# A change to a kernel

A Trainium2 kernel in raw Bass. Each change is traced through the code before it is run; then its result is given, and at the end why.

## The inputs

From the reference program:

~~~python
D_MODEL = 2048
BATCH = 1
SEQ = 256
DEPTH = 1
DEC_BATCH = 8
DEC_SEQ = 4
PAST_LEN = 2048
PAGE_SIZE = 128
MIX_A = D_MODEL // 2
MIX_B = D_MODEL - MIX_A
A_HEAD = 64
A_HEADS = MIX_A // A_HEAD
A_DECAY_RANK = 64
A_ICL_RANK = 64
A_GATE_RANK = 128
A_GN_EPS = A_HEAD * 1e-5
B_HEADS = 4
B_DV = MIX_B // B_HEADS
B_DQK = B_DV // 2
B_CONV = 4
B_CHUNK = 64
PEER_HEADS = 8
PEER_NKEYS = 128
PEER_NEXP = PEER_NKEYS * PEER_NKEYS
PEER_DKEY = 256
PEER_TOPK = 16
PEER_BLOCK = 128
NORM_EPS = 1e-6
A_SHIFT_COLS = 3 * MIX_A + A_DECAY_RANK + A_ICL_RANK + A_GATE_RANK
B_QK_COLS = 2 * B_HEADS * B_DQK
B_REST_COLS = 2 * MIX_B + 2 * B_HEADS
N_IN = A_SHIFT_COLS + B_QK_COLS + B_REST_COLS
A_SPLITS = (MIX_A, 2 * MIX_A, 3 * MIX_A, 3 * MIX_A + A_DECAY_RANK, 3 * MIX_A + A_DECAY_RANK + A_ICL_RANK)
B_SPLITS = (MIX_B, 2 * MIX_B, 2 * MIX_B + B_HEADS)
kernel_name = 'hybrid_rwkv7_mlstm_peer_step'
~~~

The reference program's inputs, by name, type and shape:

~~~text
x_prompt: float32 [1, 256, 2048]
x_sample: float32 [8, 4, 2048]
c_prompt: float32 [1, 2048]
c_sample: float32 [8, 2048]
state_rwkv_shift: float32 [1, 8, 3328]
state_rwkv_wkv: float32 [1, 8, 16, 64, 64]
state_mlstm_conv: float32 [1, 8, 3, 1024]
state_mlstm_C: float32 [1, 8, 4, 128, 256]
state_mlstm_n: float32 [1, 8, 4, 128]
state_mlstm_m: float32 [1, 8, 4]
w_ada: float32 [1, 2048, 12288]
b_ada: float32 [1, 12288]
norm_mix_g: float32 [1, 2048]
w_in: float32 [1, 2048, 6408]
a_mu: float32 [1, 3328]
a_w0: float32 [1, 1024]
a_w2: float32 [1, 64, 1024]
a_a0: float32 [1, 1024]
a_a2: float32 [1, 64, 1024]
a_g2: float32 [1, 128, 1024]
a_kk: float32 [1, 1024]
a_ka: float32 [1, 1024]
a_rk: float32 [1, 16, 64]
a_lnw: float32 [1, 1024]
a_lnb: float32 [1, 1024]
b_conv_w: float32 [1, 4, 1024]
b_conv_b: float32 [1, 1024]
b_ig_bias: float32 [1, 4]
b_fg_bias: float32 [1, 4]
b_norm_g: float32 [1, 1024]
w_out: float32 [1, 2048, 2048]
norm_ffn_g: float32 [1, 2048]
peer_wq: float32 [1, 2048, 2048]
peer_keys: float32 [1, 2, 8, 128, 128]
peer_u: float32 [1, 16384, 2048]
peer_v: float32 [1, 16384, 2048]
w_ada_final: float32 [2048, 4096]
b_ada_final: float32 [4096]
norm_final_g: float32 [2048]
~~~

## The kernel

This version passes the check below. Parts that the changes do not touch are left out, as marked.

~~~python
import math
from contextlib import ExitStack
import numpy as np
import concourse.bass as bass
from concourse import mybir
F32 = mybir.dt.float32
F32R = mybir.dt.float32r
U32 = mybir.dt.uint32
ALU = mybir.AluOpType
ACT = mybir.ActivationFunctionType
AX = mybir.AxisListType
P = 128
D = 2048
KT = D // P
TP, NB, TS = 256, 8, 4
SM = NB * TS
N = TP + SM
NS = NB + 1
MIX = D // 2
MT = MIX // P
# ... lines 21 to 23 left out
BH, DQK, DV = 4, 128, 256
CONV = 4
L = 64
CH = TP // L
PAIRS = CH // 2
HG = 8
PH, NK, TOPK = 8, 128, 16
NEG = -3.0e38
# ... lines 32 to 42 left out
PRM, PRM_N = columns([
# ... lines 44 to 57 left out
M_AUX = M_SILC + KT * 32
M_ADAS = M_AUX + (AUX_N + 7) // 8 * 8
M_YMIX = M_ADAS + D
M_H = M_YMIX + KT * N
M_Q = M_H + KT * N
# ... lines 63 to 80 left out
def constants():
# ... lines 82 to 118 left out
    comp = np.zeros((P, 38))
# ... lines 120 to 130 left out
class Chain:
    def __init__(self, eng, sem):
        self.eng, self.sem, self.n = eng, sem, 0
    def link(self, ins):
        self.n = self.n + 1
        ins.then_inc(self.sem, 1)
        self.eng.wait_ge(self.sem, self.n)
def build(nc, T):
    ctx = ExitStack()
    with ctx:
        kept = ctx.enter_context(nc.sbuf_tensor("kept", [P, M_BASE], F32))
        staged = ctx.enter_context(nc.sbuf_tensor("staged", [P, ARENA - M_BASE], F32))
        ps = [ctx.enter_context(nc.psum_tensor(f"bank{i}", [P, 512], F32)) for i in range(8)]
        sems = {}
        def S(name):
            if name not in sems:
                sems[name] = ctx.enter_context(nc.semaphore(name))
            return sems[name]
# ... lines 149 to 155 left out
        def cst0(name, rows=P):
            return words(M_CST0 + CST0[name][0], CST0[name][1], rows=rows)
        def cst1(name, *dims, rows=P):
            return words(M_CST1 + CST1[name][0], *(dims or (CST1[name][1],)), rows=rows)
        def prm(name, i=None, n=1, rows=P, first=0):
            at, size = PRM[name]
            return words(M_PRM + at + (i or 0), n if i is not None else size, rows=rows, first=first)
        def aux(name, *dims, rows=P):
            return words(M_AUX + AUX[name][0], *(dims or (AUX[name][1],)), rows=rows)
        def over(v, axis, n):
            v = v.unsqueeze(axis)
            return v.broadcast_to([n if i == axis else d for i, d in enumerate(v.shape)])
# ... lines 168 to 233 left out
        ar = words(M_Q, MT, 2, N)
# ... lines 235 to 238 left out
        kk = words(m1, MT, N)
        sig = words(M_H, MT, N)
        lg = words(M_H + MT * N, MT, N)
        flat = MT * N
        sigf, lgf, kdf, kf, vf = (words(a, flat) for a in (M_H, M_H + flat, b0 + flat, za, za + flat))
        sq = ar[:, :, 1, :]
        headed = words(M_AUX, N, rows=64, first=64)
# ... lines 246 to 253 left out
        cen = words(m3, 2, MT, CH)
# ... lines 255 to 345 left out
        def samp(v):
            names = " ".join("xyz"[:len(v.shape) - 2])
            return v[..., TP:N].rearrange(f"p {names} (b t) -> p {names} b t", t=TS)
# ... lines 349 to 386 left out
        HEAD_ORDER = (0, 4, 1, 5, 2, 6, 3, 7)
        def head_bank(f):
            return 2 * (f // 4) + f % 2
# ... lines 390 to 394 left out
        def head_rows(f, n=8):
            return slice(64 + 32 * (f // 4), 64 + 32 * (f // 4) + n)
# ... lines 397 to 536 left out
        def _(pool):
# ... lines 538 to 541 left out
            def store_c(h):
                pool.wait_ge(S("upd_used"), (h + 1) * NS)
                pool.dma_start(T["c_s"][h], cring[:, h % 2]).then_inc(S(f"c_stored{h % 2}"), 16)
                pool.dma_start(T["c_p"][h], c_out[:, h % 2]).then_inc(S(f"cp_stored{h % 2}"), 16)
            def lo(n, i=0):
                for at, c in enumerate(half_order(n)):
                    cols = slice(c * D // 2, (c + 1) * D // 2)
                    pool.wait_ge(S("hi_ready"), i * 8 + (2 * dense_index(n) + at + 1))
                    pool.tensor_tensor(ring_lo[:, n % RING_SLOTS, cols], ring[n % RING_SLOTS][:, cols],
                                       hi_slot(n)[:, cols].bitcast(F32), ALU.subtract).then_inc(S("lo_ready"), 1)
# ... lines 552 to 559 left out
            for h in range(BH):
# ... lines 561 to 565 left out
                if h == 1:
                    pool.dma_start(T["m_all"], mo).then_inc(S("small_stored"), 16)
                    pool.dma_start(T["conv_all"], cvo).then_inc(S("small_stored"), 16)
                    pool.dma_start(T["shift_all"], sho).then_inc(S("small_stored"), 16)
# ... lines 570 to 576 left out
            for p in range(PAIRS):
# ... lines 578 to 581 left out
                pool.tensor_copy(Tt, over(cst1("eye"), 1, AH)).then_inc(S("eye_set"), 1)
# ... lines 583 to 593 left out
                if p == 0:
                    pool.wait_ge(S("rk_made"), 2)
                    pool.tensor_tensor(k, k, over(prm("rk"), 2, N), ALU.mult).then_inc(S("rk_ready"), 1)
# ... lines 597 to 602 left out
            pool.tensor_tensor(vm, over(vtok_s2, 2, NB), over(over(cst1("seq"), 1, 4), 3, AHD), ALU.mult).then_inc(S("vm_ready"), 1)
# ... lines 604 to 609 left out
            def pool_low(kt):
                pool.wait_ge(S("act_hi"), h2_high(kt))
                pool.tensor_tensor(h2_lo[:, kt, 0:TP], h2[:, kt, 0:TP], h2_hi[:, kt, 0:TP].bitcast(F32),
                                   ALU.subtract).then_inc(S("pool_split"), 1)
# ... lines 614 to 641 left out
            pool.tensor_tensor(samp(yn), samp(yn), over(mods[:, SH_F, :, 1:], 3, TS), ALU.add).then_inc(S("y_done"), 1)
# ... lines 643 to 647 left out
        def _(pe):
            def matmul(out, lhsT, rhs, start=True, stop=True):
                return pe.matmul(out, lhsT, rhs, start=start, stop=stop)
            def turn(out, in_):
                return pe.transpose(out, in_, ident[0:in_.shape[0], 0:in_.shape[0]])
            def norm_sum(sq, first, bank, parts, step=0):
                for kt in range(parts):
                    if kt == 0 or step:
                        pe.wait_ge(S("squares"), first + kt * step)
# ... lines 657 to 696 left out
            def early_turn(i):
                pe.wait_ge(S("ada_copied"), i + 9)
                matmul(ps[7][:, bass.ds(i * (4 * NS), 4 * NS)], early_row, cst1("fold")).then_inc(S("ada_turned"), 1)
# ... lines 700 to 703 left out
            def dense(n, hi, lo, i, bank, split=None, middle=None):
                w_hi, w_lo = hi_slot(n), ring_lo[:, n % RING_SLOTS]
                rows = [*range(MT, KT), *range(MT)] if split == "y" else [*range(KT)]
# ... lines 707 to 737 left out
            def shift_turn(b):
# ... lines 739 to 741 left out
                matmul(ps[3][:, b * 4 * NS:(b + 1) * 4 * NS], adas[:, b * P:(b + 1) * P], cst1("fold")
                       ).then_inc(S("ada_turned"), 1)
            def gate_part(b):
                pe.wait_ge(S("act_split"), SPLIT_BASE["h"] + 5 * (b + 1))
                for kt in range(4 * b, 4 * b + 4):
                    for e, (w, a) in enumerate(((wg_hi, h_hi), (wg_hi, h_lo), (wg_lo, h_hi))):
# ... lines 748 to 770 left out
            def row_spread(u):
                q, h = u // BH, u % BH
                matmul(ps[2 + u % 6][:, 0:N], cst1("sel", BH, P, rows=BH)[:, h, :],
# ... lines 774 to 783 left out
            for h in range(BH):
                mm = matmul(ps[0][:, h * SM:(h + 1) * SM], cst1("sel", BH, P, rows=BH)[:, h, :], row["wi"][:, 0:SM])
            for q, name in enumerate(("g", "ws")):
# ... lines 787 to 798 left out
            for u, (what, b, g) in enumerate(fills):
# ... lines 800 to 822 left out
            def update(h, u, bank):
                pe.wait_ge(S("upd_used"), h * NS + (u - 3 if u >= 4 else 0))
                matmul(ps[bank][:, 0:DV], kwm[QUAD[u % 4], u // 4, :], vtok_s[QUAD[u % 4], h, 0:DV]).then_inc(S("upd_ready"), 1)
            for h in range(BH):
# ... lines 827 to 830 left out
                mm.then_inc(S("num_ready"), 1)
# ... lines 832 to 834 left out
                for half in (2, 0, 1):
                    def vt(b, rows=P):
                        if half == 2:
                            return ones[0:rows, :]
                        src = vtok[:, b, h] if b < 2 else vtok_s[0:rows, h]
# ... lines 840 to 844 left out
                    if half == 2:
                        matmul(out[:, TP:N], ones, qw[:, 1, :], False, True).then_inc(S("num_ready"), 1)
                pe.wait_ge(S("head_taken"), 2 * h + 1)
                for half in range(2):
                    mm = matmul(ps[1 + half][:, TP:N], past[:, half * P:(half + 1) * P], cst1("seye"), False, True)
                mm.then_inc(S("num_ready"), 1)
                if h + 1 < BH:
                    scores(h + 1)
                pe.wait_ge(S("kwm_ready"), h + 1)
                for u in range(4):
                    update(h, u, 4 + u)
                pe.wait_ge(S("head_taken"), 2 * h + 2)
                for i in range(2):
                    mm = matmul(ps[3][:, 0:N], ones, hsq[:, i, :], i == 0, i == 1)
                mm.then_inc(S("ms_ready"), 1)
                for u in range(4, NB):
                    update(h, u, u)
                pe.wait_ge(S("upd_used"), h * NS + 5)
                out = ps[4][:, 0:DV + 1]
                matmul(out, ktok[:, 0, h, :], vtok[:, 0, h, :], True, False)
# ... lines 865 to 870 stand in the diff
            for f in range(MT):
                for q, w in enumerate((aux("w2"), aux("a2"))):
# ... lines 873 to 883 stand in the diff
            for i, f in enumerate(HEAD_ORDER):
                if i >= 4:
                    pe.wait_ge(S("kk_done"), i - 3)
                matmul(ps[head_bank(f)][:, 0:N], cst1("sel")[head_rows(f), (f % 4) * P:(f % 4 + 1) * P],
                       words(M_AUX, N, rows=8, first=head_rows(f).start)).then_inc(S("head_spread"), 1)
            ada_more(4)
            pe.wait_ge(S("kk_done"), MT)
            pe.wait_ge(S("ops_ready"), 1)
            for p in range(PAIRS):
                pt = slice(p * P, (p + 1) * P)
                ct = [slice((2 * p + j) * L, (2 * p + j + 1) * L) for j in range(2)]
                def grams(q, src):
                    for fh in range(2):
                        for f in range(4 * fh, 4 * fh + 4):
                            for hp in range(2):
                                for j in range(2):
                                    mm = matmul(ps[2 * fh + hp][PART[j], (f % 4) * P:(f % 4 + 1) * P],
                                                src[PART[hp], f, ct[j]], ar[PART[hp], f, :, ct[j]])
# ... lines 902 to 922 left out
                tokens(3, ar[:, :, 0, :])
# ... lines 924 to 932 left out
                def times(bank, q, lhsT, rhs):
                    for h in range(8 * q, 8 * q + 8):
                        for j in range(2):
                            mm = matmul(ps[bank][PART[j], (h % 8) * L:(h % 8 + 1) * L], lhsT[PART[j], h, :], rhs[PART[j], h, :])
# ... lines 937 to 996 left out
                for f in range(MT):
                    for hp in range(2):
                        h = 2 * f + hp
                        for j in range(2):
                            out = ps[4 + j][PART[hp], f * L:(f + 1) * L]
                            matmul(out, PU[PART[j], h, 1, :], G[PART[j], h, 1, :], f == 0, False)
                        for j in range(2):
                            out = ps[4 + j][PART[hp], f * L:(f + 1) * L]
# ... lines 1005 to 1007 left out
                for j in range(2):
# ... lines 1009 to 1019 left out
                    for f in range(MT):
                        for hp in range(2):
                            mm = matmul(ps[4 + j][PART[hp], f * L:(f + 1) * L], Sc[c % 2][PART[hp], f, :],
# ... lines 1023 to 1133 left out
            for f in range(MT):
                pe.wait_ge(S("ysq_ready"), f + 1)
                one = 6 - 2 * (f % 4)
                mm = matmul(ps[2][head_rows(f, 32), 0:N], cst1("comp")[:, one:one + 32], ysq_mix[:, f, :], f % 4 == 0, f % 4 == 3)
            mm.then_inc(S("head_sum"), 1)
# ... lines 1139 to 1144 left out
            def spread(i):
# ... lines 1146 to 1148 left out
                matmul(ps[SPREAD_BANKS[i % 2]][:, 0:N], cst1("sel")[head_rows(f), (f % 4) * P:(f % 4 + 1) * P],
                       words(M_AUX, N, rows=8, first=head_rows(f).start)).then_inc(S("head_spread"), 1)
# ... lines 1151 to 1154 left out
            pe.wait_ge(S("head_inverse"), 2)
# ... lines 1156 to 1269 left out
        def _(act):
            chain = Chain(act, S("act_step"))
            eps = prm("eps", 0)
            def activate(out, in_, func, **kw):
                return act.activation(out, in_, func, **kw)
            def copy(out, in_):
                return act.activation(out, in_, ACT.Copy)
            def root(out, in_, scale, bias):
                return act.activation(out, in_, ACT.Sqrt, bias=bias, scale=scale)
            def norm_root(roots, c, bank):
                act.wait_ge(S("square_sum"), c)
                root(roots[:, 0, :], ps[bank][:, 0:N], 1.0 / D, eps).then_inc(S("norm_root"), 1)
# ... lines 1282 to 1298 left out
            def early_take(i, first):
                act.wait_ge(S("early_used"), i * 4 + 4 * (first + 1))
                act.wait_ge(S("ada_turned"), i + (first + 5))
# ... lines 1302 to 1310 left out
            act.dma_start(words(M_PRM, PRM_N), T["prm"]).then_inc(S("const_in"), 16)
            act.dma_start(words(M_CST0, CST0_N), T["cst0"]).then_inc(S("const_in"), 16)
            act.dma_start(words(M_CST1, CST1_N), T["cst1"]).then_inc(S("const_in"), 16)
            for half in range(2):
                act.dma_start(xT[:, half * 8:(half + 1) * 8], T["x"][:, half * 8:(half + 1) * 8]).then_inc(S("const_in"), 16)
            for name, src, dst in (("n0", T["n0"], aux("n0")), ("m0", T["m0"], aux("m0", rows=BH)),
# ... lines 1317 to 1321 left out
            activate(csig, craw, ACT.Sigmoid).then_inc(S("cond_sig"), 1)
            act.wait_ge(S("const_in"), 80)
            for kt in range(KT):
                ins = activate(xsq[:, kt, :], xT[:, kt, :], ACT.Square)
            ins.then_inc(S("squares"), 1)
# ... lines 1327 to 1331 left out
            for b in range(4):
# ... lines 1333 to 1342 left out
                for kt in range(4 * b, 4 * b + 4):
                    activate(h_hi[:, kt, 0:TP], hT[:, kt, 0:TP], ACT.Identity, bias=mods[:, SH_A, kt, 0:1]
# ... lines 1345 to 1351 left out
            with act.Fori(0, 2) as i:
                for j in range(4):
# ... lines 1354 to 1359 left out
                    copy(zqs[:, j % 2, :, 3:7], ps[j % 2][:, TP:N].rearrange("p (b t) -> p b t", t=TS)).then_inc(S("z_free"), 1)
# ... lines 1361 to 1363 left out
                    activate(conv[:, 1, 0:TP + 56], conv[:, 0, 0:TP + 56], ACT.Sigmoid).then_inc(S("sig_ready"), 1)
# ... lines 1365 to 1371 left out
            with act.Fori(0, 2) as i:
                for j in range(4):
# ... lines 1374 to 1377 left out
                    activate(ymix[:, bass.ds(i * 4 + (MT + j), 1)].rearrange("p o n -> p (o n)"), ps[j % 2][:, 0:N],
                             ACT.Sigmoid).then_inc(S("z_free"), 1)
            act.wait_ge(S("exp_arg"), 1)
            chain.link(activate(row["t"], row["t"], ACT.Exp, scale=-1.0))
            activate(row["t"], row["t"], ACT.Ln, bias=ones[0:BH, 0:1]).then_inc(S("exp_done"), 1)
            act.wait_ge(S("exp_arg"), 2)
            activate(row["em"], row["m"], ACT.Exp, scale=-1.0)
            activate(row["ws"], row["ws"], ACT.Exp)
            activate(row["wi"][:, 0:SM], row["wi"][:, 0:SM], ACT.Exp).then_inc(S("exp_done"), 1)
            zxs = zx[:, :, TP + 1:ZXW].rearrange("p s (b t) -> p s b t", t=5)
            shift0 = aux("shift", AT, NB)
            def take_z(i, j, n):
# ... lines 1390 to 1394 left out
                copy(zxs[:, j % 2, :, 1:5], ps[j % 2][:, TP:N].rearrange("p (b t) -> p b t", t=TS)).then_inc(S("z_free"), 1)
# ... lines 1396 to 1409 left out
            for u in range(2 * BH):
                act.wait_ge(S("bc_ready"), u + 1)
                copy(bc[:, u // BH, u % BH, :], ps[2 + u % 6][:, 0:N]).then_inc(S("bc_done"), 1)
            act.wait_ge(S("zx_free"), AT + 2)
            activate(low[0:64, 0, :], low[0:64, 0, :], ACT.Tanh)
            activate(low[:, 1, :], low[:, 1, :], ACT.Sigmoid).then_inc(S("low_ready"), 1)
            for _ in range(3):
                ada_more(1)
            def decays(h):
                act.wait_ge(S("d_ready"), h + 1)
                activate(dd[:, 0, 0:TP + P], dd[:, 0, 0:TP + P], ACT.Exp, scale=-1.0)
                activate(dd[0:SM, 0, TP + P:DW], dd[0:SM, 0, TP + P:DW], ACT.Exp, scale=-1.0).then_inc(S("d_exp"), 1)
            decays(0)
            ada_more(1)
            for h in range(BH):
                act.wait_ge(S("num_ready"), 3 * h + 1)
# ... lines 1426 to 1435 stand in the diff
            act.wait_ge(S("c_new"), BH)
            for f in range(MT):
# ... lines 1438 to 1445 stand in the diff
            ins.then_inc(S("ka_ready"), 1)
            ada_more(4)
# ... lines 1448 to 1454 stand in the diff
            ada_more(4)
            for slot in range(2):
                act.wait_ge(S(f"cp_stored{slot}"), 32)
            act.wait_ge(S("n_stored"), 16)
            for p in range(PAIRS):
                for u, dst in enumerate((vtok2, ktok2, G, AV)):
                    for half in range(2):
                        act.wait_ge(S("tok_ready"), 8 * p + 2 * u + half + 1)
                        out = dst[:, 8 * half:8 * half + 8]
                        if u >= 2:
                            out = out[:, :, 2 if u == 2 else 0]
                        copy(out, ps[4 + half][:, :].rearrange("p (h x) -> p h x", h=8)).then_inc(S("tok_done"), 1)
                    if u == 0:
                        ada_more(1)
                        ada_more(1)
                ada_more(2)
# ... lines 1471 to 1493 left out
                for j in range(2):
# ... lines 1495 to 1499 left out
                    copy(ymix[:, 0:MT, (2 * p + j) * L:(2 * p + j + 1) * L],
# ... lines 1501 to 1509 left out
            for hp in range(2):
                ins = copy(W_s[:, :, hp, :], ps[4 + hp][:, 0:P].rearrange("p (f i) -> p f i", f=2))
            ins.then_inc(S("sample_copied"), 1)
# ... lines 1513 to 1515 left out
            for f in range(MT):
                ins = activate(k[:, f, :], k[:, f, :], ACT.Identity, bias=prm("lnb", f))
            ins.then_inc(S("bonus_ready"), 1)
            act.wait_ge(S("yt_sum"), 1)
            for hp in range(2):
                ins = copy(Yt[:, :, hp, :], ps[2 + hp][:, 0:P].rearrange("p (f i) -> p f i", f=2))
            ins.then_inc(S("sample_copied"), 1)
# ... lines 1523 to 1525 left out
            for fi in range(2):
                ins = copy(ymix[:, fi:MT:2, TP:N], ps[2][:, fi * P:(fi + 1) * P].rearrange("p (g t) -> p g t", g=4))
            ins.then_inc(S("y_taken"), 1)
            ada_store(7)
            for f in range(MT):
                act.wait_ge(S("centred"), f + 1)
                activate(ysq_mix[:, f, :], ymix[:, f, :], ACT.Square).then_inc(S("ysq_ready"), 1)
            act.wait_ge(S("head_sum"), 2)
            root(headed, ps[2][64:128, 0:N], 1.0 / AHD, prm("gneps", 0, rows=64, first=64)).then_inc(S("head_root"), 1)
# ... lines 1535 to 1537 left out
            for i, f in enumerate(HEAD_ORDER):
# ... lines 1539 to 1542 left out
            def square_out(i, j, m):
# ... lines 1544 to 1546 left out
                activate(x1sq[:, 1 + j % 2, :], x1[:, bass.ds(i * 4 + m, 1)].rearrange("p o n -> p (o n)"), ACT.Square
# ... lines 1548 to 1555 left out
            for at, kt in enumerate(HI_ORDER):
# ... lines 1557 to 1562 left out
                else:
                    act.wait_ge(S("xn_ready"), xn_made(kt))
                    activate(h2_hi[:, kt, 0:TP], h2[:, kt, 0:TP], ACT.Identity, bias=mods[:, SH_C, kt, 0:1]
# ... lines 1566 to 1571 left out
            for b in range(3):
                w = P if b < 2 else SM
                act.wait_ge(S("scores"), b + 1)
                for q in range(4):
                    ins = copy(sc[0:w, b, 4 * q:4 * q + 4].rearrange("p g k -> p (g k)"), ps[4 * (b % 2) + q][0:w, :])
                ins.then_inc(S("score_copied"), 1)
            for s, (what, q) in enumerate(segments):
                n0 = n_p + s * SEG
                def tile(i, j, ahead=True):
# ... lines 1581 to 1583 left out
                    if what == "u":
                        activate(acts[q % 2][:, bass.ds(i * 4 + j, 1), :].rearrange("p o n -> p (o n)"), ps[j % 4][:, 0:N],
                                 ACT.Gelu).then_inc(S("gelu_done"), 1)
                def y_square(kt):
                    act.wait_ge(S("out_taken"), 48 + kt + 1)
                    activate(ysq[:, kt, :], xo[:, kt, :], ACT.Square).then_inc(S("squares"), 1)
# ... lines 1590 to 1610 left out
                elif s == 0:
# ... lines 1612 to 1615 left out
                    activate(best, best, ACT.Exp).then_inc(S("exp_done"), 1)
# ... lines 1617 to 1644 left out
        def _(dve):
# ... lines 1646 to 1648 left out
            stt = dve.scalar_tensor_tensor
            def ts(out, in_, s1, s2, op0, op1=None):
                if op1 is None:
                    return dve.tensor_scalar(out, in_, s1, None, op0)
                return dve.tensor_scalar(out, in_, s1, s2, op0, op1)
# ... lines 1654 to 1662 left out
            tt(wg_lo, aux("wg", KT, 36), wg_hi.bitcast(F32), ALU.subtract).then_inc(S("act_split"), 1)
# ... lines 1664 to 1672 left out
            for b in range(4):
# ... lines 1674 to 1676 left out
                tt(m, m, over(prm("bada", SH_A * KT + 4 * b, 4), 2, NS), ALU.add).then_inc(S("inputs_ready"), 1)
                dve.wait_ge(S("inputs_ready"), 1 + 2 * b + 1)
                tt(hs[:, kts], hs[:, kts], over(mods[:, SH_A, kts, 1:], 3, TS), ALU.add).then_inc(S("inputs_ready"), 1)
                for kt in range(4 * b, 4 * b + 4):
                    dve.wait_ge(S("act_hi"), HI_BASE["h"] + 5 * b + kt % 4 + 1)
                    stt(out=h_lo[:, kt, 0:TP], in0=hT[:, kt, 0:TP], scalar=mods[:, SH_A, kt, 0:1],
                        in1=h_hi[:, kt, 0:TP].bitcast(F32), op0=ALU.add, op1=ALU.subtract).then_inc(S("act_split"), 1)
# ... lines 1684 to 1688 left out
            CW = TP + 56
            dve.wait_ge(S("inputs_ready"), 11)
            for is_k in range(2):
                scale = 1.0 if is_k == 0 else DQK ** -0.5
                for j in range(4):
# ... lines 1694 to 1699 left out
                    link(ts(conv[:, 0, 0:CW], z[:, 0:CW], wcol[0], prm("convb", n), ALU.mult, ALU.add))
                    for tap in range(1, CONV):
                        ins = stt(out=conv[:, 0, 0:CW], in0=z[:, tap:tap + CW], scalar=wcol[tap], in1=conv[:, 0, 0:CW],
                                  op0=ALU.mult, op1=ALU.add)
                        if tap < CONV - 1:
                            link(ins)
                    ins.then_inc(S("conv_ready"), 1)
                    dve.wait_ge(S("sig_ready"), n + 1)
                    stt(out=qk[:, n, 0:TP], in0=conv[:, 0, 0:TP], scalar=scale, in1=conv[:, 1, 0:TP], op0=ALU.mult, op1=ALU.mult)
                    c4 = [conv[:, e, TP + 3:TP + 3 + 56].rearrange("p (b t) -> p b t", t=7)[:, :, 0:TS] for e in range(2)]
                    stt(out=qk[:, n, TP:N].rearrange("p (b t) -> p b t", t=TS), in0=c4[0], scalar=scale, in1=c4[1],
                        op0=ALU.mult, op1=ALU.mult).then_inc(S("zq_free"), 1)
            dve.wait_ge(S("gates_ready"), 1)
            ts(row["i"], ps[2][0:BH, 0:N], prm("gatebias", 0, rows=BH), None, ALU.add)
            link(ts(row["f"], ps[2][32:32 + BH, 0:N], prm("gatebias", 0, rows=BH, first=32), None, ALU.add))
            stt(out=row["t"], in0=row["f"], scalar=-1.0, in1=row["f"], op0=ALU.mult, op1=ALU.max).then_inc(S("exp_arg"), 1)
            dve.wait_ge(S("exp_done"), 1)
            link(stt(out=row["f"], in0=row["f"], scalar=0.0, in1=row["t"], op0=ALU.min, op1=ALU.subtract))
            link(dve.tensor_tensor_scan(row["b"], cst1("breset", rows=BH), row["f"], 0.0, ALU.mult, ALU.add))
            link(tt(row["g"], row["i"], row["b"], ALU.subtract))
            link(dve.tensor_copy(row["g2"], row["g"]))
            ts(row["g2"][:, 0:1], row["g"][:, 0:1], 0.0, None, ALU.max)
            link(tt(row["g2"][:, TP:N:TS], row["g"][:, TP:N:TS], aux("m0", rows=BH), ALU.max))
            link(dve.tensor_tensor_scan(row["mx"], cst1("mreset", rows=BH), row["g2"], 0.0, ALU.add, ALU.max))
            tt(row["m"], row["b"], row["mx"], ALU.add)
            ts(row["ws"][:, 0:TP], row["g"][:, 0:TP], row["mx"][:, TP - 1:TP], None, ALU.subtract)
            tt(samp(row["ws"]), samp(row["g"]), over(row["mx"][:, TP + 3:N:TS], 2, TS), ALU.subtract)
            link(tt(row["wi"][:, 0:SM].rearrange("p (b t) -> p b t", t=TS), over(aux("m0", rows=BH), 2, TS),
                    samp(row["mx"]), ALU.subtract))
            dve.tensor_copy(mo, row["m"][:, TP - 1:N:TS]).then_inc(S("exp_arg"), 1)
            zxs = zx[:, :, TP + 1:ZXW].rearrange("p s (b t) -> p s b t", t=5)
            zds = zd[:, 0, TP:ZXW - 1].rearrange("p (b t) -> p b t", t=5)
            def shift_z(i, j, n, dst, at):
                def pick_(a, m):
                    return a[:, m] if isinstance(i, int) else a[:, bass.ds(i * 4 + m, 1)].rearrange("p o n -> p (o n)")
                mu = prm("mu", n) if isinstance(i, int) else prm("mu")[:, bass.ds(i * 4 + n, 1)]
# ... lines 1736 to 1738 left out
                link(tt(zd[:, 0, 0:ZXW - 1], z[:, 0:ZXW - 1], z[:, 1:ZXW], ALU.subtract))
                out = pick_(dst, at)
                stt(out=out[:, 0:TP], in0=zd[:, 0, 0:TP], scalar=mu, in1=z[:, 1:TP + 1], op0=ALU.mult, op1=ALU.add)
                stt(out=out[:, TP:N].rearrange("p (b t) -> p b t", t=TS), in0=zds[:, :, 1:5], scalar=mu,
                    in1=zxs[:, j % 2, :, 1:5], op0=ALU.mult, op1=ALU.add)
                dve.tensor_copy(pick_(sho, n), z[:, TP:ZXW:5]).then_inc(S("zx_free"), 1)
            for first, count, dst in ((0, 2, r), (8, 4, words(za, 2 * MT, N))):
                base = chain.n
                with dve.Fori(0, count) as i:
                    chain.n = i * 4 + base
                    for j in range(4):
                        shift_z(i, j, first + j, dst, j)
# ... lines 1751 to 1759 left out
            for u, (what, b, g) in enumerate(fills):
                dve.wait_ge(S("turn_ready"), u + 1)
                src = ps[(4, 5, 0, 1)[u % 4]][:, :]
                if what == "v":
                    out = vtok[:, b] if b < 2 else vtok_s
                    ins = dve.tensor_copy(out[:, 2 * g:2 * g + 2, 0:DV], src.rearrange("p (h d) -> p h d", h=2))
                else:
                    out = ktok[:, b] if b < 2 else ktok_s
                    ins = tt(out, src.rearrange("p (h d) -> p h d", h=BH), over(colg[:, b, 1, :], 2, P), ALU.mult)
                ins.then_inc(S("turn_done"), 1)
            dve.wait_ge(S("turn_done"), 9)
            dve.wait_ge(S("bc_done"), 2 * BH)
            incl, sincl = cst1("incl"), cst1("sincl", rows=SM)
            n0 = aux("n0", BH, NB)
            def decays(h):
# ... lines 1775 to 1777 left out
                ts(dd[:, 0, 0:TP], mx[:, 0:TP], colg[:, 0, 0, h:h + 1], 0.0, ALU.subtract, ALU.max)
                ts(dd[:, 0, TP:TP + P], mx[:, P:TP], colg[:, 1, 0, h:h + 1], 0.0, ALU.subtract, ALU.max)
                ts(dd[0:SM, 0, TP + P:DW], mx[0:SM, TP:N], colg[0:SM, 2, 0, h:h + 1], 0.0, ALU.subtract,
                   ALU.max).then_inc(S("d_ready"), 1)
            def past_queries(h):
                link(tt(qw[:, 0, :], qk[:, h, TP:N], wib[:, h, :], ALU.mult))
                tt(qw[:, 1, :].rearrange("p (b t) -> p b t", t=TS), qw[:, 0, :].rearrange("p (b t) -> p b t", t=TS),
                   over(n0[:, h, :], 2, TS), ALU.mult)
                tt(qwm, over(qw[:, 0, :], 1, NB), cst1("seqcol", NB, SM), ALU.mult)
            def keys_by_quad(h):
                tt(kwm, over(ktok_s[:, h, :], 1, 2), over(cst1("quad"), 2, P), ALU.mult).then_inc(S("kwm_ready"), 1)
# ... lines 1789 to 1801 left out
            for h in range(BH):
                dve.wait_ge(S("num_ready"), 3 * h + 2)
                if h:
                    dve.wait_ge(S("c_new"), h)
                link(stt(out=rec[:, 0, :], in0=ps[3][:, 0:N], scalar=-1.0, in1=bc[:, 1, h, :], op0=ALU.mult, op1=ALU.max))
                link(tt(rec[:, 0, :], ps[3][:, 0:N], rec[:, 0, :], ALU.max))
                link(dve.reciprocal(rec[:, 0, :], rec[:, 0, :]))
                dve.wait_ge(S("num_ready"), 3 * h + 3)
# ... lines 1810 to 1816 left out
                for u in range(NB):
                    dve.wait_ge(S("upd_ready"), h * NS + u + 1)
                    c_u = cring[:, h % 2, u, :]
                    stt(out=c_u, in0=c_u, scalar=wib[:, h, u * TS + 3:u * TS + 4], in1=ps[4 + u % 4][:, 0:DV], op0=ALU.mult,
                        op1=ALU.add).then_inc(S("upd_used"), 1)
                link(tt(n_out[:, h, 1:NS], n0[:, h, :], wib[:, h, TS - 1:SM:TS], ALU.mult))
                dve.wait_ge(S("upd_ready"), h * NS + NS)
                tt(n_out[:, h, 1:NS], n_out[:, h, 1:NS], ps[4][:, DV + 1:DV + 1 + NB], ALU.add)
                dve.tensor_copy(n_out[:, h, 0:1], ps[4][:, DV:DV + 1])
                dve.tensor_copy(c_out[:, h % 2, :], ps[4][:, 0:DV]).then_inc(S("upd_used"), 1)
                if h + 1 < BH:
                    keys_by_quad(h + 1)
                dve.wait_ge(S("num_used"), h + 1)
                dve.wait_ge(S("ms_root"), h + 1)
                link(dve.reciprocal(rec[:, 1, :], rec[:, 1, :]))
                for i in range(2):
                    n = 2 * h + i
                    ins = stt(out=hh[:, i, :], in0=hh[:, i, :], scalar=prm("bnorm", n), in1=rec[:, 1, :], op0=ALU.mult,
                              op1=ALU.mult)
                link(ins)
                tt(ymix[:, MT + 2 * h:MT + 2 * h + 2, :], ymix[:, MT + 2 * h:MT + 2 * h + 2, :], hh,
                   ALU.mult).then_inc(S("c_new"), 1)
# ... lines 1839 to 1869 stand in the diff
            def operand(step, cols):
                if step == 0:
                    tt(ar[:, :, 1, cols], r[:, :, cols], ar[:, :, 1, cols], ALU.mult)
                elif step == 1:
                    tt(B[:, :, cols], B[:, :, cols], kd[:, :, cols], ALU.mult).then_inc(S("ops_ready"), 1)
                else:
                    tt(kd[:, :, cols], k[:, :, cols], kd[:, :, cols], ALU.mult).then_inc(S("ops_ready"), 1)
            for step in range(3):
                dve.wait_ge(S("decays_ready"), min(step + 2, 3))
                operand(step, slice(0, P))
            both, eye = cst1("both"), cst1("eye")
            for p in range(PAIRS):
                for q in range(2):
                    for g in range(4):
                        fh, hp = g // 2, g % 2
                        dve.wait_ge(S("gram_ready"), 8 * p + 4 * q + 2 * fh + 2)
                        tt(G[:, 8 * fh + hp:8 * fh + 8:2, 3 * q:3 * q + 2, :].rearrange("p h e t -> p h (e t)"),
# ... lines 1887 to 1912 left out
                if p == PAIRS - 1:
                    dve.tensor_copy(Ti_s, over(cst1("seye"), 1, 4))
                    dve.tensor_copy(Tt_s, over(cst1("seye"), 1, 4))
                n = 4 * p - 2 if p else 0
                for fh in range(2):
                    fs = slice(4 * fh, 4 * fh + 4)
                    for j in range(2):
# ... lines 1920 to 1924 left out
                        after = ar[:, fs, 1, (2 * p + j) * L:(2 * p + j + 1) * L]
                        tt(after, after, src[:, :, 0:L], ALU.add)
                        tt(Mt[:, fs, j, :], src[:, :, L:2 * L], over(eye, 1, 4), ALU.add).then_inc(S("mr_done"), 1)
                for j in range(2):
# ... lines 1929 to 1931 left out
                    tt(out, ps[2 + j][:, :].rearrange("p (f i) -> p f i", f=MT), over(cen[:, 1, :, c], 2, AHD),
                       ALU.mult).then_inc(S("state_step"), 1)
            dve.wait_ge(S("gram_ready"), GRAMS + 1)
            for hp in range(2):
                tt(G_s[:, :, :, hp, :], ps[hp][:, 0:256].rearrange("p (q f x) -> p q f x", q=2, f=2),
                   over(over(cst1("sboth"), 1, 2), 1, 2), ALU.mult).then_inc(S("gram_done"), 1)
            for e, dst in enumerate((Btok_s, vtok_s2)):
                dve.tensor_copy(dst.rearrange("p h x -> p (h x)"), ps[e][:, 256:512]).then_inc(S("tok_done"), 1)
            def mask_s(i):
                tt(mk_s, G_s[:, 0, :, :, 0:SM].rearrange("p f e t -> p (f e) t"), over(cst1("slevel", 2, SM)[:, i], 1, 4),
# ... lines 1942 to 1952 left out
            tt(armz[:, 1], over(ar[:, :, 1, TP:N], 2, NB), over(cst1("seqcol", NB, SM), 1, MT),
# ... lines 1954 to 1957 left out
            tt(SAm, over(SA_s, 2, NB), over(over(cst1("seq"), 1, 4), 3, AHD), ALU.mult).then_inc(S("sample_products"), 1)
            dve.wait_ge(S("act_hi"), HI_BASE["y"] + 1)
            tt(y_lo[:, MT:KT], ymix[:, MT:KT], y_hi[:, 0:MT].bitcast(F32), ALU.subtract).then_inc(S("act_split"), 1)
# ... lines 1961 to 1968 left out
            for f in range(MT):
                dve.wait_ge(S("mean_sum"), f + 1)
                stt(out=ymix[:, f, :], in0=ps[(2, 3, 6, 7)[f % 4]][:, 0:N], scalar=-1.0 / AHD, in1=ymix[:, f, :], op0=ALU.mult,
# ... lines 1972 to 1976 left out
            dve.wait_ge(S("head_root"), 2)
            dve.reciprocal(headed, headed).then_inc(S("head_inverse"), 1)
            def low_part(i):
                f = HEAD_ORDER[i]
                dve.wait_ge(S("act_hi"), HI_BASE["y"] + 1 + i + 1)
                tt(y_lo[:, f], ps[GATE_BANKS[i % 2]][:, 0:N], y_hi[:, y_at(f)].bitcast(F32), ALU.subtract
                   ).then_inc(S("act_split"), 1)
            dve.wait_ge(S("bonus_ready"), 2)
            for i, f in enumerate(HEAD_ORDER):
                y, s_, g_ = ymix[:, f, :], ps[SPREAD_BANKS[i % 2]][:, 0:N], ps[GATE_BANKS[i % 2]][:, 0:N]
                dve.wait_ge(S("head_spread"), MT + i + 1)
                link(stt(out=s_, in0=y, scalar=prm("lnw", f), in1=s_, op0=ALU.mult, op1=ALU.mult))
# ... lines 1989 to 2001 left out
            def gated_add(src, dst, gate, gate_s):
                own = src[:, TP:N].rearrange("p (b t) -> p b t", t=TS)
                link(tt(own, own, over(gate_s, 2, TS), ALU.mult))
                stt(out=dst[:, 0:TP], in0=src[:, 0:TP], scalar=gate, in1=dst[:, 0:TP], op0=ALU.mult, op1=ALU.add)
# ... lines 2006 to 2035 left out
            def h2_low(kt):
                dve.wait_ge(S("act_hi"), h2_high(kt))
                stt(out=h2_lo[:, kt, 0:TP], in0=h2[:, kt, 0:TP], scalar=mods[:, SH_C, kt, 0:1],
                    in1=h2_hi[:, kt, 0:TP].bitcast(F32), op0=ALU.add, op1=ALU.subtract).then_inc(S("act_split"), 1)
# ... lines 2040 to 2043 left out
            for at, kt in enumerate(XN_ORDER):
                h2_row(kt)
                if at == 1:
                    link(tt(h2[:, :, TP:N], h2[:, :, TP:N], over(ps[3][:, TP:N], 1, KT), ALU.mult))
                    tt(h2s, h2s, over(mods[:, SH_C, :, 1:], 3, TS), ALU.add).then_inc(S("inputs_ready"), 1)
# ... lines 2049 to 2057 left out
            for b in range(3):
                w = P if b < 2 else SM
                R = slice(0, w)
# ... lines 2061 to 2063 left out
                def best16(src, rest, out, index, groups):
                    for g in range(groups):
                        ins = dve.max(out[R, g, 0:8], src[R, g])
                    link(ins)
                    for g in range(groups):
                        dve.max_index(index[R, g, 0:8], out[R, g, 0:8], src[R, g])
                        ins = dve.match_replace(rest[R, g], out[R, g, 0:8], src[R, g], NEG)
                    link(ins)
                    for g in range(groups):
                        ins = dve.max(out[R, g, 8:16], rest[R, g])
                    link(ins)
                    for g in range(groups):
                        ins = dve.max_index(index[R, g, 8:16], out[R, g, 8:16], rest[R, g])
# ... lines 2077 to 2099 left out
            for b in range(3):
                R = slice(0, P if b < 2 else SM)
                link(dve.tensor_reduce(psum8[R, b, 0], best[R, b], AX.X, ALU.add))
                link(dve.reciprocal(psum8[R, b, 1], psum8[R, b, 0]))
                ins = tt(pick[R, b, 2].rearrange("p (h s) -> p h s", h=PH), best[R, b], over(psum8[R, b, 1], 2, TOPK), ALU.mult)
            ins.then_inc(S("picks_ready"), 1)
            for b in range(3):
                w = P if b < 2 else SM
                dve.wait_ge(S("picks_turned"), b + 1)
                ins = dve.tensor_copy(pickT[:, :, b * P:b * P + w],
                                      ps[4 + b][:, 0:3 * P].rearrange("p (q t) -> p q t", q=3)[:, :, 0:w])
            ins.then_inc(S("picks_copied"), 1)
# ... lines 2112 to 2136 left out
            def split_acts(n, q, at, i=0):
# ... lines 2138 to 2141 left out
                tt(act_lo[:, n % 2], a, act_hi[:, n % 2].bitcast(F32), ALU.subtract).then_inc(S("acts_split"), 1)
# ... lines 2143 to 2212 left out
            tt(yns, samp(xo), over(gain3[:, :, 1:], 3, TS), ALU.mult).then_inc(S("final_step"), 1)
            dve.wait_ge(S("norm_root"), 3)
            dve.reciprocal(ps[3][:, 0:N], rms3[:, 0, :]).then_inc(S("final_step"), 1)
# ... lines 2216 to 2230 left out
def kernel(x_prompt, x_sample, c_prompt, c_sample, state_rwkv_shift, state_rwkv_wkv, state_mlstm_conv,
# ... lines 2232 to 2240 left out
    prm = np.zeros((P, PRM_N), f)
# ... lines 2242 to 2265 left out
    ins = {
# ... lines 2267 to 2300 left out
~~~

## The check

Each version is built for the chip and then run in the instruction-level simulator with its race detector on. The run must end, and the outputs must be finite and agree with the reference within bounds. A version can fail by a data race, a semaphore race, a deadlock, NaN or inf, wrong values, a read of memory that it has not written, or a refusal by the build. The simulator fills memory that was never written with NaN and refuses most reads of bytes that still belong to an earlier tile.

## Change 1, to the kernel above

~~~diff
--- before.py
+++ after.py
@@ -865,6 +865,11 @@
                 matmul(out, ktok[:, 1, h, :], vtok[:, 1, h, :], False, True)
                 matmul(ps[4][:, DV + 1:DV + 1 + NB], ktok_s[0:SM, h, :], cst1("seq", rows=SM)).then_inc(S("upd_ready"), 1)
             pe.wait_ge(S("upd_used"), BH * NS - 1)
+            pe.wait_ge(S("kksq_ready"), 1)
+            for f in range(MT):
+                one = 6 - 2 * (f % 4)
+                mm = matmul(ps[5][head_rows(f, 32), 0:N], cst1("comp")[:, one:one + 32], sq[:, f, :], f % 4 == 0, f % 4 == 3)
+            mm.then_inc(S("head_sum"), 1)
             ada_more(3)
             pe.wait_ge(S("low_ready"), 1)
             pe.wait_ge(S("ms_root"), BH)
@@ -873,11 +878,6 @@
                     if f >= 2:
                         pe.wait_ge(S("low_used"), 2 * (f - 2) + q + 1)
                     matmul(ps[2 * q + f % 2][:, 0:N], w[PART[q], f * P:(f + 1) * P], low[PART[q], 0, :]).then_inc(S("low_sum"), 1)
-            pe.wait_ge(S("kksq_ready"), 1)
-            for f in range(MT):
-                one = 6 - 2 * (f % 4)
-                mm = matmul(ps[4][head_rows(f, 32), 0:N], cst1("comp")[:, one:one + 32], sq[:, f, :], f % 4 == 0, f % 4 == 3)
-            mm.then_inc(S("head_sum"), 1)
             ada_more(4)
             pe.wait_ge(S("low_used"), 2 * MT)
             pe.wait_ge(S("head_inverse"), 1)
@@ -1426,10 +1426,21 @@
                 copy(past, ps[0][:, 0:DV]).then_inc(S("head_taken"), 1)
                 if h + 1 < BH:
                     decays(h + 1)
+                if h == BH - 1:
+                    act.wait_ge(S("num_ready"), 3 * BH)
+                    for f in range(4):
+                        activate(sq[:, f, :], k[:, f, :], ACT.Square, scale=prm("kk", f))
                 act.wait_ge(S("num_used"), h + 1)
                 activate(hsq, hh, ACT.Square).then_inc(S("head_taken"), 1)
+                if h == BH - 1:
+                    for f in range(4, MT):
+                        ins = activate(sq[:, f, :], k[:, f, :], ACT.Square, scale=prm("kk", f))
+                    ins.then_inc(S("kksq_ready"), 1)
                 act.wait_ge(S("ms_ready"), h + 1)
                 root(rec[:, 1, :], ps[3][:, 0:N], 1.0 / DV, eps).then_inc(S("ms_root"), 1)
+            act.wait_ge(S("upd_used"), BH * NS)
+            act.wait_ge(S("head_sum"), 1)
+            root(headed, ps[5][64:128, 0:N], 1.0, prm("zero", 0, rows=64, first=64)).then_inc(S("head_root"), 1)
             ada_more(3)
             act.wait_ge(S("c_stored0"), 32)
             act.wait_ge(S("small_stored"), 48)
@@ -1438,8 +1449,6 @@
                 for q, dst, bias in ((0, sig, "w0"), (1, B, "a0")):
                     act.wait_ge(S("low_sum"), 2 * f + q + 1)
                     activate(dst[:, f, :], ps[2 * q + f % 2][:, 0:N], ACT.Sigmoid, bias=prm(bias, f)).then_inc(S("low_used"), 1)
-            act.wait_ge(S("head_sum"), 1)
-            root(headed, ps[4][64:128, 0:N], 1.0, prm("zero", 0, rows=64, first=64)).then_inc(S("head_root"), 1)
             act.wait_ge(S("low_used"), 2 * MT)
             for f in range(MT):
                 ins = activate(kd[:, f, :], B[:, f, :], ACT.Identity, bias=omk[:, f:f + 1], scale=prm("ka", f))
@@ -1448,7 +1457,13 @@
             act.wait_ge(S("logs_ready"), 1)
             rate = -math.exp(-0.5)
             activate(growth, growth, ACT.Exp, scale=rate)
-            activate(ar[:, :, 0, :], sig, ACT.Exp, scale=rate).then_inc(S("decays_ready"), 1)
+            chunks = ar[:, :, 0, 0:TP].rearrange("p f (c t) -> p f c t", t=L)
+            lgp = lg[:, :, 0:TP].rearrange("p f (c t) -> p f c t", t=L)
+            activate(chunks[:, :, :, 1:L], lgp[:, :, :, 0:L - 1], ACT.Exp, scale=rate)
+            activate(chunks[:, :, :, 0], cen[:, 0], ACT.Exp, scale=-rate)
+            own, lgs = samp(ar[:, :, 0, :]), samp(lg)
+            activate(own[:, :, :, 1:TS], lgs[:, :, :, 0:TS - 1], ACT.Exp, scale=rate)
+            activate(own[:, :, :, 0], lgs[:, :, :, 0], ACT.Exp, scale=0.0).then_inc(S("decays_ready"), 1)
             activate(ar[:, :, 1, :], lg, ACT.Exp, scale=rate).then_inc(S("decays_ready"), 1)
             act.wait_ge(S("k_new"), 1)
             activate(kd, lg, ACT.Exp, scale=-rate).then_inc(S("decays_ready"), 1)
@@ -1839,31 +1854,30 @@
                 if h + 2 < BH:
                     decays(h + 2)
             dve.wait_ge(S("c_new"), BH)
-            link(tt(kk, k, over(prm("kk"), 2, N), ALU.mult))
             ts(omk, prm("ka"), -1.0, 1.0, ALU.mult, ALU.add)
-            tt(sq, kk, kk, ALU.mult).then_inc(S("kksq_ready"), 1)
+            dve.wait_ge(S("head_root"), 1)
+            link(ts(headed, headed, 1e-12, None, ALU.max))
+            dve.reciprocal(headed, headed).then_inc(S("head_inverse"), 1)
             dve.wait_ge(S("c_stored1"), 32)
+            dve.wait_ge(S("small_stored"), 48)
             for f in range(MT):
                 dve.wait_ge(S("low_used"), 2 * f + 1)
                 ins = dve.tensor_tensor_scan(lg[:, f, :], cst1("wreset"), sig[:, f, :], 0.0, ALU.mult, ALU.add)
             link(ins)
-            dve.wait_ge(S("head_root"), 1)
-            link(ts(headed, headed, 1e-12, None, ALU.max))
-            dve.reciprocal(headed, headed).then_inc(S("head_inverse"), 1)
             centre, end = lg[:, :, L // 2 - 1:TP:L], lg[:, :, L - 1:TP:L]
             dve.tensor_copy(cen[:, 0], centre)
             dve.tensor_copy(cen_s, lg[:, :, TP + TS - 1:N:TS])
             link(tt(cen[:, 1], end, centre, ALU.subtract))
             link(tt(cen[:, 1, :, 0:CH - 1], cen[:, 1, :, 0:CH - 1], cen[:, 0, :, 1:CH], ALU.add))
             lgp = lg[:, :, 0:TP].rearrange("p f (c t) -> p f c t", t=L)
-            link(tt(lgp, lgp, over(cen[:, 0], 3, L), ALU.subtract))
-            tt(sigf, lgf, sigf, ALU.subtract).then_inc(S("logs_ready"), 1)
+            tt(lgp, lgp, over(cen[:, 0], 3, L), ALU.subtract).then_inc(S("logs_ready"), 1)
+            for i, f in enumerate(HEAD_ORDER):
+                dve.wait_ge(S("head_spread"), i + 1)
+                stt(out=kk[:, f, :], in0=k[:, f, :], scalar=prm("kk", f), in1=ps[head_bank(f)][:, 0:N], op0=ALU.mult,
+                    op1=ALU.mult).then_inc(S("kk_done"), 1)
+            dve.wait_ge(S("kk_done"), MT)
             dve.wait_ge(S("ka_ready"), 1)
             tt(kf, kf, kdf, ALU.mult).then_inc(S("k_new"), 1)
-            for i, f in enumerate(HEAD_ORDER):
-                dve.wait_ge(S("head_spread"), i + 1)
-                tt(kk[:, f, :], kk[:, f, :], ps[head_bank(f)][:, 0:N], ALU.mult).then_inc(S("kk_done"), 1)
-            dve.wait_ge(S("kk_done"), MT)
             link(tt(B, B, kk, ALU.mult))
             dve.wait_ge(S("decays_ready"), 1)
             stt(out=ar[:, :, 0, :], in0=kk, scalar=-1.0, in1=ar[:, :, 0, :], op0=ALU.mult, op1=ALU.mult)
~~~

### Trace

1. Hunks in order.
   - PE: the head-sum matmuls move before the low-rank matmuls, from `ps[4]` to `ps[5]`, behind `upd_used` 35 and `kksq_ready` 1.
   - PE: the old block after the low-rank loop goes.
   - ACT: the squares of `k` scaled by `prm("kk", f)` go into `sq` during the last head, and ACT now raises `kksq_ready`. The root into `headed` moves before `ada_more(3)`, behind `upd_used` 36 and `head_sum` 1.
   - ACT: the old `head_sum` wait and root after the low-rank loop go.
   - ACT: `ar[:, :, 0, :]` is filled from shifted `lg` and `cen[:, 0]` in four pieces.
   - DVE: `kk` and `sq` products go; `omk` stays; the headed clamp and reciprocal move up; `small_stored` 48 is added; the `sigf` subtraction goes; `kk` becomes an stt on `k` and the spread bank, before `kf` is overwritten.

2. PE, bank 5. Per head the updates u = 0..3 use banks 4..7 and u = 4..7 use banks 4..7 again. For h = 3, u = 5 is read by the DVE stt whose increment makes `upd_used` 27 + 6 = 33. The wait for 35 covers it and all eight reads. The ninth product of the head is in bank 4, which the new block does not touch. Output rows are `head_rows(f, 32)`: f = 0..3 on 64:96, f = 4..7 on 96:128. These are separate quadrants, with start on f % 4 == 0 each. The groups do not clear one another. Bank usage inside `ada_more` is left out.

3. Is there a cycle at the last head? ACT copies `past` (head_taken 7), and PE's past matmuls wait for 2*3+1 = 7, then raise `num_ready` to 12. ACT waits for 12, squares four rows, waits for `num_used` 4, squares `hh` (head_taken 8), squares four more rows and raises `kksq_ready`. PE's ones matmuls wait for 8 and raise `ms_ready`; ACT raises `ms_root` 4. DVE finishes its updates (36) and reaches `c_new` 4. PE passes 35 and `kksq_ready`, and raises `head_sum`; ACT passes 36 and 1, and raises `head_root`. Both then do `ada_more(3)`. No cycle shows.

4. What lies under `sq` = `ar[:, :, 1, :]` when ACT writes it early? `ar` starts at `M_Q`, row f of `sq` at `M_Q + (2f+1)*N`. The split after `num_ready` 12 and `num_used` 4 looks cut to two tensors there, but the layout lines are left out, so this stays open. Likewise the first 288 words of `M_AUX` on rows 64:128, now overwritten before `aux("a2")` rows 64:128 are read by the low-rank matmuls: the column order in AUX is left out. `k` itself is complete for ACT through `zx_free` AT + 2.

5. Values of the shifted decay. Old: exp(rate*(lg − sig)) after centring. For t ≥ 1 within a chunk, lg[t] − sig[t] = lg[t−1], both centred alike, provided `wreset` is 1 there. At t = 0 it is −centre, and `scale=-rate` on `cen[:, 0]` gives that. For samples, which are not centred, t = 0 gives 0, and scale 0.0 gives 1. Shapes are [P, 8, 4, 63], [P, 8, 4], [P, 8, 8, 3] and [P, 8, 8], matching on both sides. Whether `growth`, exponentiated just before, spans `cen[:, 0]` is in left-out lines. DVE's later link changes only `cen[:, 1]`.

6. DVE `kk`. For i = 0, f = 0 reads bank 0; i = 4, f = 2 reuses bank 0 after PE's wait on `kk_done` 1; i = 7, f = 7 reads bank 3 after `kk_done` 4. The stt reads the unmodified `k`, and `kf` is rewritten only after `kk_done` 8. One PSUM tensor input, legal. PE's `head_inverse` 1 is met before the scans. No fault in order or count.

7. Waits that went with the removed blocks. The old DVE line `tt(sq, kk, kk, ALU.mult).then_inc(S("kksq_ready"), 1)` came just after `ts(omk, prm("ka"), -1.0, 1.0, ALU.mult, ALU.add)`. PE waited for it, raised `head_sum`, and ACT waited `head_sum` 1 after the low-rank loop. That chain did two things: it ordered `sq`, and it carried the `omk` write to ACT. ACT reads `omk` in
   `activate(kd[:, f, :], B[:, f, :], ACT.Identity, bias=omk[:, f:f + 1], scale=prm("ka", f))`.
   What carries it now?

8. ACT's waits before that read, one by one.
   - `kksq_ready` now comes from ACT itself, so `head_sum` 1 says nothing about DVE after `upd_used` 35.
   - `upd_used` 36: raised inside the head loop, before `omk`.
   - `c_new` 4: raised by the last tt of the head loop; `ts(omk, ...)` is issued after it.
   - `c_stored0` and `small_stored`: Pool's stores, which follow `upd_used` and earlier work.
   - `low_sum`: raised by PE behind `low_ready`, `ms_root` 4 and `low_used`, all ACT increments.
   - `low_used` 16: ACT's own.

   `omk`'s ts carries no increment. DVE's next increments are the chain link and `head_inverse`. The first waiter on `head_inverse` shown is PE, after all of `low_sum` and before the spreads. The next signal ACT takes from DVE is `logs_ready`, after the `ka` loop.

9. Could `ada_more` restore the order? Its body is left out, but DVE between `c_new` and `logs_ready` is printed whole in the diff. Its only increments are the chain and `head_inverse` before `logs_ready`, neither naming an ada step. A wait on DVE's private chain or on `head_inverse` inside `ada_more` would be strange, as `ada_more(3)` also preceded that point in the passing version, where `head_inverse` depended on later PE work. So no path reaches ACT's first read of `omk[:, 0:1]`. The Trainium skill's big-picture page says engines run in parallel and order only through semaphores. In time the write likely lands long before the read, so the values would probably be right; the missing edge is what a race detector sees.

10. Other removed order: `sig` is no longer rewritten by DVE, which lowers conflicts. The second decay activation over `ar[:, :, 1, :]` follows `head_sum`, so PE has finished `sq`.

11. Weighing: arithmetic, bank reuse and progress hold where printed. The overlays of step 4 and the `growth` extent are possible faults only. The unordered pair, DVE write of `omk` against ACT read as bias, exists on every schedule. The forecast is a data race on SBUF.

Verdict before the run: it fails with a data race (chance of passing: 8 in 100).

### Result

The version failed with a data race.

~~~text
RaceCondition: Single-core race (core 0)
READ(staged) without proper synchronization with prior op WRITE(staged) which is DVE instruction #374, but this READ is only synchronized with DVE instructions through #373.
Prior Instruction I-17428 : DVE TensorScalarPtr wait:S[c_new]>=4 out=[dt.float32@staged_set+3544:[[43168, 128], [1, 8]]] in=[dt.float32@kept_set+1586:[[10040, 128], [1, 8]], -1, 1] op0=AluOpType.mult reverse0=False op1=AluOpType.add reverse1=False apply_transpose=False is_tensor_scalar_addr=False is_scalar_tensor_tensor=False is_tensor_tensor_scan=False negate_second_output=False 
Current Instruction I-15303 : ACT Activation wait:S[low_used]>=16 out=[dt.float32@staged_set+25520:[[43168, 128], [1, 288]]] in=[dt.float32@staged_set+23216:[[43168, 128], [1, 288]], dt.float32@staged_set+3544:[[43168, 128], [1, 1]], dt.float32@kept_set+1586:[[10040, 128], [1, 1]], 0] func=ActivationFunctionType.Identity 
~~~

## Trying a fix

Steps 7 to 9 found this: I-17428, DVE #374, is the `omk` write at staged+3544, and I-15303 is ACT's bias read, ordered only through #373. `head_inverse` 1 follows that write on DVE and needs nothing later from ACT, so waiting there needs no new semaphore.

~~~diff
--- before.py
+++ after.py
@@ -1451,4 +1451,5 @@
                     activate(dst[:, f, :], ps[2 * q + f % 2][:, 0:N], ACT.Sigmoid, bias=prm(bias, f)).then_inc(S("low_used"), 1)
             act.wait_ge(S("low_used"), 2 * MT)
+            act.wait_ge(S("head_inverse"), 1)
             for f in range(MT):
                 ins = activate(kd[:, f, :], B[:, f, :], ACT.Identity, bias=omk[:, f:f + 1], scale=prm("ka", f))
~~~

The reciprocal that raises `head_inverse` comes after the `omk` write in DVE order, so ACT's wait covers #374. It cannot close a cycle: DVE needs only `head_root` 1, which ACT raises earlier. The second increment follows the first on DVE, so the count is safe. The remaining risk is a fault after the `ka` loop that the race hid, such as `growth` reaching `cen[:, 0]`; the printed arithmetic there holds. Chance of passing: 86 in 100.

The patched version passed the check.

The run confirms that the wait orders ACT after the `omk` write, and that no hidden fault stops this check; the patched version was not run on a chip. This cures the fault. ACT also waits for the clamp and reciprocal of `headed`; the change stays whole. The reciprocal also stands behind `c_new` 4 and the clamp's `link`, but both are DVE's own increments, and ACT already waits for `c_new` 4 before the sigmoids, so they close no cycle.

## Why change 1 failed

The Trainium skill's big-picture page gives the rule: engines run in parallel and synchronize only through semaphores. Before the change, DVE's `kksq_ready`, raised after the `omk` write, reached ACT through PE's `head_sum`. On a chip the order is equally missing. The tiny write would likely land long before ACT finishes sixteen sigmoids, so actual harm is unclear (not run).

The trace in hindsight. The verdict before the run was right. Steps 7 and 8 decided it: they follow the lost `kksq_ready` to `head_sum` chain and find no DVE signal raised after the `omk` write that ACT takes before `logs_ready`. Recounted, `upd_used` 33 and 35, `head_taken` 7 and 8, `num_ready` 12 and banks 0 and 3 hold. Steps 2, 4 and 5 left the banks of `ada_more`, the layout under `sq` and `headed`, and the extent of `growth` open on left-out lines; the patched version keeps those lines and passes, which settles them for the simulator only. Step 9 partly guessed at the body of `ada_more`; the message confirms that no edge came from there.

To carry over. When a semaphore's increment moves to another engine or goes, list every earlier read and write on the old engine that it also covered, such as the write of a small constant like `omk`, and find what now orders each later access that conflicts with it.
